# A change to a kernel

A Trainium2 kernel in Tile. Each change is traced through the code before it is run; then its result is given, and at the end why.

## The inputs

From the reference program:

~~~python
D_MODEL = 1024
BATCH = 1
SEQ = 512
DEPTH = 2
HEAD_DIM = 64
N_SLOTS = 8
DILATED_GROUPS = ((128, 1), (512, 4), (2048, 16))
N_GROUPS = len(DILATED_GROUPS)
HALF_SPAN = 64
BLK = 64
ATT_WIDTH = N_SLOTS * HEAD_DIM
QKV_WIDTH = N_GROUPS * 3 * ATT_WIDTH
ALIBI_MAX = 8.0
POOL_WINDOWS = (2, 4, 8, 16)
POOL_GROUP = 128
POOL_WIDTH = len(POOL_WINDOWS) * POOL_GROUP
IN_WIDTH = QKV_WIDTH + POOL_WIDTH + 2 * D_MODEL
D_FF = -(-8 * D_MODEL // (3 * 256)) * 256
ALPHA = (2 * DEPTH) ** 0.25
BETA = (8 * DEPTH) ** -0.25
LN_EPS = 1e-5
N_MOD = 6
kernel_name = "hybrid_dilated_attn_pool_deepnorm_adaln"
_drawn_inputs = setup_inputs
def setup_inputs(seed: int = 0) -> dict:
    key = jax.random.key(seed)
    ks = jax.random.split(key, 20)
    f32 = jnp.float32
    nrm = lambda k, shape, s: jax.random.normal(k, shape, f32) * s
    L = DEPTH
    return {
        "x": nrm(ks[0], (BATCH, SEQ, D_MODEL), 1.0),
        "c": nrm(ks[1], (BATCH, D_MODEL), 1.0),
        "w_ada": nrm(ks[2], (L, D_MODEL, N_MOD * D_MODEL), 0.2 * D_MODEL ** -0.5),
        "b_ada": nrm(ks[3], (L, N_MOD * D_MODEL), 0.01),
        "w_in": nrm(ks[4], (L, D_MODEL, IN_WIDTH), D_MODEL ** -0.5),
        "w_pool_mix": nrm(ks[5], (L, len(POOL_WINDOWS), POOL_GROUP, POOL_GROUP), POOL_GROUP ** -0.5),
        "pool_scale": 1.0 + nrm(ks[6], (L, POOL_WIDTH), 0.1),
        "w_att_out": nrm(ks[7], (L, ATT_WIDTH, D_MODEL), ATT_WIDTH ** -0.5),
        "w_pool_out": nrm(ks[8], (L, POOL_WIDTH, D_MODEL), POOL_WIDTH ** -0.5),
        "w_o": nrm(ks[9], (L, D_MODEL, D_MODEL), BETA * D_MODEL ** -0.5),
        "ln1_g": 1.0 + nrm(ks[10], (L, D_MODEL), 0.05),
        "ln1_b": nrm(ks[11], (L, D_MODEL), 0.02),
        "w_ffn_in": nrm(ks[12], (L, D_MODEL, 2 * D_FF), D_MODEL ** -0.5),
        "w_ffn_out": nrm(ks[13], (L, D_FF, D_MODEL), BETA * D_FF ** -0.5),
        "ln2_g": 1.0 + nrm(ks[14], (L, D_MODEL), 0.05),
        "ln2_b": nrm(ks[15], (L, D_MODEL), 0.02),
    }
def setup_inputs(seed=0):
    import zlib
    import numpy as np
    out = dict(_drawn_inputs(seed))
    spreads = {}
    factors = {'b_ada': 6.908}
    for name, (base, spread) in spreads.items():
        noise = np.random.default_rng([zlib.crc32(name.encode()), seed]).standard_normal(out[name].shape)
        drawn = base * np.exp(spread * noise) if base else spread * noise
        out[name] = __import__('jax').numpy.asarray(drawn.astype(out[name].dtype))
    for name, factor in factors.items():
        out[name] = (out[name] * factor).astype(out[name].dtype)
    return out
~~~

## The kernel

This version passes the check below.

~~~python
import math
from contextlib import ExitStack
import numpy as np
import concourse.bacc as bacc
import concourse.bass as bass
import concourse.tile as tile
from concourse import mybir
from concourse._compat import with_exitstack
from concourse.bass_utils import run_bass_kernel_spmd
F32 = mybir.dt.float32
F32R = mybir.dt.float32r
AF = mybir.ActivationFunctionType
ALU = mybir.AluOpType
D = 1024
S = 512
L = 2
HD = 64
NH = 8
NG = 3
RATES = (1, 4, 16)
SPAN = 64
ATT = NH * HD
WINDOWS = (2, 4, 8, 16)
DFF = 2816
P = 128
KD = D // P
KF = DFF // P
NT = S // P
ALPHA = (2 * L) ** 0.25
EPS = 1e-5
NEG = -1e30
NRES = 5
TAIL_MIX = "g0x8 g1 c0 g1x2 c0x4 g1x5 g2 c1 g2 c1x2 c0 c1 g2 c0 c1 g2x5 c0x2 c1 c2 c1 g3 c0 g3 c1 c2 g3 c2 hx2 g3 h c2 c1 c2 g3 c1 g3x2 h g3 c3x3 h nx2 c2 c3 h c2 c3 c2x2 nx5 c2 nx2 c3 n c3x3 nx2 c3"
TAIL_FFN = "g0 h g1 g0x3 h g0 c0 g2 c0 h c0 g1 h g1x3 g2 c0 c1 g2 c1 g3x2 c1 g2 c0 g2 c1 c0 hx2 c2 h g3 c0x2 g3x2 c0x2 h c2x2 nx2 c1x2 c2x2 nx2 c2 c1 c3 c1x2 c3x2 c1 c3 n c3 c2x3 n c2 nx3 c3 n c3x4 nx6"
TAIL_END = "g0x5 c0x2 g1x5 c0x2 c1x2 g2x5 c1x2 c2x2 e3 c2x2 c3x4"
NBR = 3
NW = 8
def slope(g, h):
    return 2.0 ** (-8.0 * (8 * g + h + 1) / 24.0)
class Net:
    def __init__(self, ctx, tc, a):
        self.tc = tc
        self.nc = tc.nc
        self.a = a
        pool = lambda name, bufs, **k: ctx.enter_context(tc.tile_pool(name=name, bufs=bufs, **k))
        self.cst = pool("cst", 1)
        self.sb = pool("sb", 1)
        self.ps = pool("ps", 1, space=bass.MemoryType.PSUM)
        self.dr = pool("dr", 1, space=bass.MemoryType.DRAM)
        self.n = 0
        self.plan = self.chunks()
        self.raws, self.ready = {}, {}
        self.pos = 0
        self.attn, self.ada, self.later = [], [], []
        self.gate = [[] for _ in range(2 * L)]
        self.scaled = set()
    def chunks(self):
        a, out = self.a, []
        res = lambda k: "w" if k < 4 else "g"
        for l in range(L):
            out += [(a["w_in"][l, k], res(k) if l == 0 else res(7 - k), -1) for k in range(KD)]
            out += [(a["w_in"][l, k], "w") for k in range(8, 12)]
            out += [(a["w_in"][l, k], "w") for k in range(36, 40)]
            out += [(a["w_in"][l, k], "w") for k in range(12, 36)]
            for m in range(8):
                if m % 2 == 0:
                    out.append((a["w_pool_out"][l, m // 2], "w"))
                out.append((a["w_in"][l, 48 + m], "w"))
            for m in range(8):
                if m % 2 == 0:
                    out.append((a["w_att_out"][l, m // 2], "w"))
                out.append((a["w_in"][l, 40 + m], "w"))
            out += [(a["w_o"][l, k], "w" if 3 <= k < 7 else "g", 2 * l) for k in range(KD)]
            out += [(a["w_ffn_in"][l, m], "w" if m < 4 or m >= 2 * NBR else "g", -1 if m < 2 * NBR else None) for m in range(2 * KF)]
            out += [(a["w_ffn_out"][l, k], res(k - KF + NRES) if k >= KF - NRES else "w", 2 * l + 1) for k in range(KF)]
        return out
    def prefetch(self, loads, splits, scales=None):
        n = len(self.plan)
        scales = max(splits, scales or splits)
        loads = max(loads, scales)
        info = lambda i: (self.plan[i] + (None,))[2]
        for i in range(min(n, self.pos + loads)):
            if i not in self.raws and i not in self.ready:
                self.raws[i] = self.chunk(self.plan[i][0])
        for i in range(min(n, self.pos + scales)):
            if i in self.raws and i not in self.scaled and info(i) is not None and info(i) >= 0:
                assert not self.ada
                self.scaled.add(i)
                self.nc.gpsimd.tensor_mul(self.raws[i], self.raws[i], self.gate[info(i)][0])
        for i in range(min(n, self.pos + splits)):
            if i not in self.ready:
                raw = self.raws.pop(i)
                if self.plan[i][1] == "w":
                    hi, lo = (self.t("w", [P, D], F32R, NW) for _ in range(2))
                else:
                    hi, lo = self.g([P, D], F32R), self.g([P, D], F32R)
                self.split(hi, lo, raw, info(i) == -1)
                self.ready[i] = (hi, lo)
    def weights(self, loads=7, splits=3):
        self.prefetch(max(loads, 1), max(splits, 1), loads - 1)
        w = self.ready[self.pos]
        self.ready[self.pos] = True
        self.pos += 1
        return w
    def defer(self, n, fn):
        self.later.append([n, fn])
    def slot(self):
        due, keep = [], []
        for e in self.later:
            e[0] -= 1
            (due if e[0] <= 0 else keep).append(e)
        self.later = keep
        for e in due:
            e[1]()
        self.attn = [g for g in self.attn if next(g, True) is None]
        while self.ada:
            if next(self.ada[0], True) is None:
                break
            self.ada.pop(0)
    def drain(self):
        while self.later or self.attn or self.ada:
            self.slot()
    def name(self, s):
        self.n += 1
        return f"{s}_{self.n}"
    def t(self, tag, shape, dt, bufs):
        return self.sb.tile(shape, dt, tag=tag, name=self.name(tag), bufs=bufs)
    def g(self, shape=(P, 2, S), dt=F32):
        return self.t("g", list(shape), dt, 24)
    def bank(self, tag="mm"):
        return self.ps.tile([P, S], F32, tag=tag, name=self.name(tag), bufs={"mm": 4, "s": 2, "pt": 2}[tag])
    def consts(self):
        nc, a = self.nc, self.a
        self.ident = self.cst.tile([P, P], F32, name="ident")
        self.eps = self.cst.tile([P, 1], F32, name="eps")
        self.silc = self.cst.tile([P, D], F32, name="silc")
        self.tab = self.cst.tile([P, 4, 256], F32, name="tab")
        self.qsc = self.cst.tile([P, 8], F32, name="qsc")
        self.edge = self.cst.tile([P, 4, 2, 8], F32, name="edge")
        self.bcol = self.cst.tile([P, L, 48], F32, name="bcol")
        self.pcol = self.cst.tile([P, L, 4], F32, name="pcol")
        self.mod = self.cst.tile([P, L, 48], F32, name="modc")
        one = self.cst.tile([P, P], F32, name="one")
        row = self.g([1, D])
        nc.vector.memset(self.eps, EPS)
        nc.vector.memset(one, 1.0)
        nc.scalar.dma_start(out=row, in_=a["c"])
        nc.gpsimd.dma_start(out=self.ident, in_=a["k_ident"])
        nc.gpsimd.dma_start(out=self.bcol, in_=a["b_col"])
        b1 = self.bcol[:, :, 0:32].rearrange("p l (k e) -> p l k e", e=2)[:, :, :, 1]
        for b in (b1, self.bcol[:, :, 32:48]):
            nc.gpsimd.tensor_scalar(b, b, 1.0, None, op0=ALU.add)
        nc.scalar.activation(row, row, AF.Silu)
        nc.scalar.activation(self.t("nm", [P, 1], F32, 4), self.eps, AF.Sqrt)
        self.one = one
        self.sbank = [self.bank() for _ in range(2)]
        for hf in range(2):
            nc.tensor.matmul(self.sbank[hf], lhsT=one[0:1], rhs=row[:, hf * S : hf * S + S], start=True, stop=True)
    def warm(self, n):
        for _ in range(n):
            self.nc.tensor.matmul(self.bank()[:, 0:P], lhsT=self.one, rhs=self.one, start=True, stop=True)
    def more_consts(self):
        nc, a = self.nc, self.a
        nc.gpsimd.dma_start(out=self.qsc, in_=a["k_qsc"])
        nc.gpsimd.dma_start(out=self.tab, in_=a["k_tab"])
        nc.gpsimd.dma_start(out=self.edge, in_=a["k_edge"])
        nc.gpsimd.dma_start(out=self.pcol, in_=a["p_col"])
    def chunk(self, src):
        raw = self.t("raw", [P, D], F32, 6)
        self.nc.sync.dma_start(out=raw, in_=src)
        return raw
    def split(self, dst_hi, dst_lo, src, pool=False):
        self.nc.scalar.copy(dst_hi, src)
        (self.nc.gpsimd if pool else self.nc.vector).tensor_sub(dst_lo, src, dst_hi.bitcast(F32))
    def ada_load(self, l, m):
        return self.chunk(self.a["w_ada"][l, m])
    def ada_part(self, l, m, raw):
        self.nc.vector.scalar_tensor_tensor(raw, raw, 1.0, self.silc, op0=ALU.mult, op1=ALU.mult, accum_out=self.mod[:, l, m : m + 1])
    def ada_bias(self, l, m, n):
        c = slice(m, m + n)
        self.nc.vector.tensor_add(self.mod[:, l, c], self.mod[:, l, c], self.bcol[:, l, c])
    def ada_run(self, lc, mc, lg, mg, out):
        nc = self.nc
        cols = [(lc, mc + i) for i in range(16)] if lc < L else []
        jobs = cols + [(lg, mg + i) for i in range(KD)]
        raws = {}
        for i in range(len(jobs) + 1):
            if i < len(jobs):
                raws[i] = self.ada_load(*jobs[i])
            if i >= 1:
                self.ada_part(*jobs[i - 1], raws.pop(i - 1))
            if i and i == len(cols):
                self.ada_bias(lc, mc, 16)
            yield
        self.ada_bias(lg, mg, KD)
        yield
        yield
        pt = self.bank("pt")
        nc.tensor.transpose(pt[0:KD, 0:P], self.mod[:, lg, mg : mg + KD], self.ident)
        gr = self.t("gr", [KD, P], F32, 1)
        nc.vector.tensor_copy(gr, pt[0:KD, 0:P])
        d = self.dr.tile([1, D], F32, tag="dg", name=self.name("dg"), bufs=2)
        nc.gpsimd.dma_start(out=d.rearrange("o (k p) -> (o k) p", k=KD), in_=gr)
        row = self.g([P, D])
        nc.gpsimd.dma_start(out=row, in_=d.broadcast_to([P, D]))
        out.append(row)
    def mm3(self, out, whi, wlo, xhi, xlo, first, last):
        mm = self.nc.tensor.matmul
        mm(out, lhsT=whi, rhs=xhi, start=first, stop=False)
        mm(out, lhsT=whi, rhs=xlo, start=False, stop=False)
        mm(out, lhsT=wlo, rhs=xhi, start=False, stop=last)
    def proj(self, out, w, x, ks, woff=0, cols=slice(None), ends=None):
        hi, lo = w
        a, b = ends or (ks[0], ks[-1])
        for k in ks:
            o = woff + k * P
            xk = x(k)
            self.mm3(out[:, cols], hi[:, o : o + P], lo[:, o : o + P], xk[:, 0, cols], xk[:, 1, cols], k == a, k == b)
    def rstd(self, ss, n=1, scale=1.0 / D):
        nc = self.nc
        r = self.t("rs", [P, n], F32, 4)
        ve = self.t("ve", [P, n], F32, 4)
        tmp = self.t("nt", [P, n], F32, 4)
        nc.scalar.activation(r, ss, AF.Sqrt, bias=self.eps, scale=scale)
        nc.vector.tensor_scalar(ve, ss, -0.5 * scale, -0.5 * EPS, op0=ALU.mult, op1=ALU.add)
        nc.vector.reciprocal(r, r)
        if n == 1:
            nc.vector.scalar_tensor_tensor(tmp, r, ve, r, op0=ALU.mult, op1=ALU.mult)
        else:
            nc.vector.tensor_mul(tmp, r, ve)
            nc.vector.tensor_mul(tmp, tmp, r)
        nc.vector.scalar_tensor_tensor(r, tmp, 1.5, r, op0=ALU.add, op1=ALU.mult)
        return r
    def new_h(self):
        self.hA = [self.t("h", [P, 4, 2, S], F32R, 2) for _ in range(2)]
    def h(self, k):
        return self.hA[k // 4][:, k % 4]
    def h_turn(self, hn):
        nc = self.nc
        pbs = []
        for b in range(2):
            pb = self.bank("s")
            for i in range(4):
                k = 4 * b + i
                nc.tensor.transpose(pb[:, i * P : i * P + P], hn[:, k * P : k * P + P], self.ident)
            pbs.append(pb)
        return pbs
    def first_h(self):
        nc = self.nc
        xin = self.a["x"].rearrange("(r i) d -> r i d", r=NT)
        xs = [self.g([P, D]) for _ in range(NT)]
        for t in range(NT):
            nc.sync.dma_start(out=xs[t], in_=xin[t])
        hnT = [self.g([P, 2, S]) for _ in range(4)]
        hs = [self.g([P, D]) for _ in range(NT)]
        self.araw = {}
        self.first_ada(0, 0)
        self.prefetch(1, 0)
        self.first_ada(1, 0)
        mv = self.t("mv4", [P, NT, 2], F32, 1)
        nm = self.t("nm4", [P, NT], F32, 1)
        rs = {}
        def stat(t):
            st = self.t("bst", [P, 2, 6], F32, 2)
            for i in range(2):
                nc.vector.bn_stats(out=st[:, i, :], in_=xs[t][:, i * S : i * S + S])
            nc.vector.bn_aggr(out=mv[:, t], in_=st)
        def stat_act(t):
            ns = self.t("nm", [P, 1], F32, 4)
            nc.scalar.activation(hs[t], xs[t], AF.Identity, scale=1.0 / D, accum_out=mv[:, t, 0:1])
            nc.scalar.activation(ns, mv[:, t, 0:1], AF.Copy, scale=-(D ** -0.5))
            nc.scalar.activation(hs[t], xs[t], AF.Square, bias=ns, scale=D ** -0.5, accum_out=mv[:, t, 1:2])
        def root(t):
            nc.vector.tensor_scalar(nm[:, t : t + 2], mv[:, t : t + 2, 0], -1.0, None, op0=ALU.mult)
            rs[t // 2] = self.rstd(mv[:, t : t + 2, 1], 2, 1.0)
        def norm(t, eng):
            r = rs[t // 2][:, t % 2 : t % 2 + 1]
            eng.tensor_scalar(hs[t], xs[t], nm[:, t : t + 1], r, op0=ALU.add, op1=ALU.mult)
        late = []
        def turn(t, rest=()):
            for b in range(2):
                pb = self.bank("pt" if b else "s")
                for i in range(4):
                    k = 4 * b + i
                    nc.tensor.transpose(pb[:, i * P : i * P + P], hs[t][:, k * P : k * P + P], self.ident)
                for i in range(2):
                    o = hnT[2 * b + i][:, :, t * P : t * P + P]
                    s = pb[:, i * 2 * P : (i + 1) * 2 * P].rearrange("p (a n) -> p a n", a=2)
                    if (b, i) in rest:
                        late.append((o, s))
                    else:
                        nc.scalar.copy(o, s)
        def silc(hf):
            nc.scalar.copy(self.silc[:, hf * S : hf * S + S], self.sbank[hf])
        stat(0)
        stat(1)
        root(0)
        norm(0, nc.gpsimd)
        norm(1, nc.gpsimd)
        stat_act(2)
        silc(0)
        stat(3)
        root(2)
        silc(1)
        norm(2, nc.vector)
        norm(3, nc.gpsimd)
        turn(0)
        turn(1)
        self.ada_part(0, 0, self.araw[0][0])
        self.ada_part(0, 1, self.araw[0][1])
        self.ada_bias(0, 0, 2)
        turn(2)
        turn(3, ((0, 1), (1, 0), (1, 1)))
        self.warm(9)
        self.prefetch(1, 1)
        return hnT, late
    def first_ada(self, k, stage):
        if stage == 0:
            self.araw[k] = [self.ada_load(0, 2 * k + c) for c in range(2)]
        else:
            for c in range(2):
                self.ada_part(0, 2 * k + c, self.araw[k][c])
            self.ada_bias(0, 2 * k, 2)
    def first_h_tile(self, hnT, k, late=()):
        nc = self.nc
        hh = self.h(k)
        src = hnT[k // 2][:, k % 2, :]
        nc.vector.tensor_scalar(src, src, self.mod[:, 0, 2 * k + 1 : 2 * k + 2], self.mod[:, 0, 2 * k : 2 * k + 1], op0=ALU.mult, op1=ALU.add)
        nc.scalar.copy(hh[:, 0, :], src)
        for o, i in late:
            nc.vector.tensor_copy(o, i)
        nc.vector.tensor_sub(hh[:, 1, :], src, hh[:, 0, :].bitcast(F32))
    def values(self, l, hnT, late=()):
        nc = self.nc
        self.vb = [self.g([P, 2, S]) for _ in range(NT)]
        w, pv = {}, {}
        def part(k, p, g, steps=(0, 1, 2)):
            hh, tk, c = self.h(k), slice(p * P, p * P + P), slice(g * S, g * S + S)
            for i in steps:
                hi, wi = ((0, 0), (1, 0), (0, 1))[i]
                nc.tensor.matmul(pv[p, g], lhsT=hh[:, hi, tk], rhs=w[k][wi][:, c], start=k == 0 and i == 0, stop=k == KD - 1 and i == 2)
        def done(p, g):
            if (p + g) % 2:
                nc.vector.tensor_copy(self.vb[p][:, g, :], pv[p, g])
            else:
                nc.scalar.copy(self.vb[p][:, g, :], pv[p, g])
        if hnT is not None:
            first = [(p, g) for g in range(2) for p in range(NT)][:7]
            for (p, g), tag in zip(first, ["mm"] * 4 + ["s"] * 2 + ["pt"]):
                pv[p, g] = self.bank(tag)
            self.first_h_tile(hnT, 0, late)
            self.first_ada(1, 1)
            for k in range(KD):
                w[k] = self.weights(2, 2 if k + 1 < KD else 1)
                if k + 2 < KD:
                    self.first_ada(k + 2, 0)
                for i in range(3):
                    for p, g in first:
                        part(k, p, g, (i,))
                    if i == 0 and k + 1 < KD:
                        self.first_h_tile(hnT, k + 1)
                if k + 2 < KD:
                    self.first_ada(k + 2, 1)
            for p, g in first:
                done(p, g)
            rest = [(3, 1)]
        else:
            rest = [(p, g) for p in range(NT) for g in range(2)]
        for p, g in rest:
            pv[p, g] = self.bank("pt" if p in (0, 3) else "mm")
            for k in range(KD):
                if k not in w:
                    w[k] = self.weights(4, 1)
                part(k, p, g)
                if hnT is None and k % 4 == 3:
                    yield
            if (p, g) == (3, 1):
                self.prefetch(4, 2)
            done(p, g)
        self.vs = [self.g([P, 2, S]) for _ in range(3)]
        def shifted(j, vp):
            for b, tag in enumerate(("s", "pt")):
                sh = range(4) if b == 0 else range(4, 5)
                pt = self.bank(tag)
                for i, s in enumerate(sh):
                    nc.tensor.transpose(pt[:, i * P : i * P + P], vp[:, s].rearrange("d u c -> d (u c)"), self.ident)
                for i, s in enumerate(sh):
                    o = self.vs[s // 2][:, s % 2, j * P : j * P + P]
                    if i % 2:
                        nc.scalar.copy(o, pt[:, i * P : i * P + P])
                    else:
                        nc.vector.tensor_copy(o, pt[:, i * P : i * P + P])
        for j in range(4):
            self.slot()
            pb = self.bank()
            self.proj(pb, self.weights(), self.h, range(KD))
            self.defer(2, lambda j=j, vp=self.padded(pb): shifted(j, vp))
    def padded(self, pb):
        nc = self.nc
        vp = self.t("kp", [P, 5, 8, 16], F32, 5)
        src = pb.rearrange("d (c u t) -> d t u c", c=16, u=8)
        nc.gpsimd.memset(vp[:, 0, 0:4], 0.0)
        nc.gpsimd.memset(vp[:, 4, 4:8], 0.0)
        nc.scalar.copy(vp[:, 0:4, 4:8], src[:, :, 0:4])
        nc.vector.tensor_copy(vp[:, 1:5, 0:4], src[:, :, 4:8])
        return vp
    def stacked(self, full, his, los):
        nc = self.nc
        sides = (slice(0, 64), slice(64, 128))
        for h, hs in enumerate(sides):
            nc.scalar.copy(his[h][hs], full[hs])
        for h, hs in enumerate(sides):
            nc.vector.tensor_sub(los[h], full[hs], his[h][hs].bitcast(F32))
    def key_tiles(self, pb):
        full = self.padded(pb)
        ks = [self.t("kp", [P, 5, 8, 16], F32R, 5) for _ in range(4)]
        self.stacked(full, ks, (ks[2][0:64], ks[3][64:128]))
        for k in (ks[0], ks[2]):
            self.nc.gpsimd.tensor_copy(k[64:128], k[0:64].bitcast(F32))
        for k in (ks[1], ks[3]):
            self.nc.gpsimd.tensor_copy(k[0:64], k[64:128].bitcast(F32))
        return ks
    def query_tiles(self, pb, j):
        full = self.t("q0", [P, S], F32, 2)
        o = full.rearrange("d (t c) -> d t c", t=4)
        self.nc.scalar.activation(o, pb.rearrange("d (c t) -> d t c", t=4), AF.Copy, scale=self.qsc[:, j : j + 1])
        q = self.g([P, 2, S], F32R)
        self.stacked(full, (q[:, 0], q[:, 1]), (q[64:128, 0], q[0:64, 1]))
        return q
    def pair_queries(self, pb, sc):
        q = self.g([P, 2, S], F32R)
        self.nc.scalar.activation(q[:, 0], pb, AF.Copy, scale=sc)
        self.nc.vector.scalar_tensor_tensor(q[:, 1], pb, sc, q[:, 0].bitcast(F32), op0=ALU.mult, op1=ALU.subtract)
        return q
    def pair_keys(self, pb):
        nc = self.nc
        ks = [self.g([P, NT, 2, P], F32R) for _ in range(2)]
        src = pb.rearrange("d (t k) -> d t k", t=NT)
        sides = (slice(0, 64), slice(64, 128))
        for k in ks:
            for h, hs in enumerate(sides):
                nc.gpsimd.memset(k[hs, :, 1 - h].bitcast(F32), 0.0)
        for h, hs in enumerate(sides):
            nc.scalar.copy(ks[0][hs, :, h], src[hs])
        for h, hs in enumerate(sides):
            nc.vector.tensor_sub(ks[1][hs, :, h], src[hs], ks[0][hs, :, h].bitcast(F32))
        return ks
    def qk(self, l, j):
        out = {}
        for nm in ("q0", "k0", "q1", "k1", "q2", "k2"):
            self.slot()
            pb = self.bank()
            self.proj(pb, self.weights(), self.h, range(KD))
            if nm == "k0":
                out[nm] = self.key_tiles(pb)
            elif nm == "q0":
                out[nm] = self.query_tiles(pb, j)
            elif nm[0] == "q":
                out[nm] = self.pair_queries(pb, self.qsc[:, 4 + j : 5 + j])
            else:
                out[nm] = self.pair_keys(pb)
        return out
    def attention(self, j, x, res):
        nc = self.nc
        st = self.t("st", [P, 2, 4, 2, 2], F32, 2)
        sta = self.t("sta", [P, 4, 2, 2], F32, 2)
        pr, ptr, pvs = {}, {}, {}
        def scores(blk):
            s, tt = divmod(blk, 2)
            pr[blk] = self.g([P, 2, 2, 256])
            sc = [self.bank("s") for _ in range(2)]
            for ti in range(2):
                t = 2 * tt + ti
                tk = slice(t * P, t * P + P)
                mm = nc.tensor.matmul
                for h in range(2):
                    if s == 0:
                        o = sc[h][:, ti * 256 : ti * 256 + 256]
                        q, ks = x["q0"][:, h, tk], x["k0"]
                        k = lambda z: z[:, t : t + 2].rearrange("d b u c -> d (b u c)")
                        mm(o, lhsT=q, rhs=k(ks[h]), start=True, stop=False)
                        mm(o, lhsT=q, rhs=k(ks[2 + h]), start=False, stop=True)
                    else:
                        o = sc[ti][:, h * 256 : h * 256 + 256]
                        q, ks = x[f"q{h + 1}"], x[f"k{h + 1}"]
                        k = lambda z: z[:, t].rearrange("d h k -> d (h k)")
                        self.mm3(o, q[:, 0, tk], q[:, 1, tk], k(ks[0]), k(ks[1]), True, True)
            for ti in range(2):
                t = 2 * tt + ti
                for h in range(2):
                    o = pr[blk][:, h, ti]
                    if s == 0:
                        tb, acc = (0 if t == 0 else 2 if t == 3 else 1), sta[:, t, h]
                        i0, i1, o2 = sc[h][:, ti * 256 : ti * 256 + 256], self.tab[:, tb], o
                    else:
                        acc = st[:, 1, t, h]
                        i0 = sc[ti].rearrange("q (g h k) -> q h g k", g=2, h=2)[:, h]
                        i1, o2 = (z.rearrange("q (g k) -> q g k", g=2) for z in (self.tab[:, 3], o))
                    nc.vector.tensor_tensor_reduce(
                        out=o2, in0=i0, in1=i1, op0=ALU.add, op1=ALU.min,
                        scale=-slope(s, 2 * j + h), scalar=3e38, accum_out=acc[:, 0:1],
                    )
                    nc.scalar.activation(o, o, AF.Exp, bias=acc[:, 0:1], scale=-1.0, accum_out=acc[:, 1:2])
        def transposes(blk):
            ptr[blk] = self.g([P, 2, S])
            if blk < 2:
                for h in range(2):
                    pt = self.bank("pt")
                    for ti in range(2):
                        for b in range(2):
                            c = (2 * ti + b) * P
                            nc.tensor.transpose(pt[:, c : c + P], pr[blk][:, h, ti, b * P : b * P + P], self.ident)
                    if h:
                        nc.vector.tensor_copy(ptr[blk][:, h], pt)
                    else:
                        nc.scalar.copy(ptr[blk][:, h], pt)
            else:
                pt = self.bank("pt")
                for h in range(2):
                    for ti in range(2):
                        c = (2 * h + ti) * P
                        nc.tensor.transpose(pt[:, c : c + P], pr[blk][:, h, ti, 0:P], self.ident)
                o = ptr[blk].rearrange("k h (t b q) -> k (h t) b q", t=2, b=2)
                i = pr[blk].rearrange("q h t (b k) -> q (h t) b k", b=2)
                nc.vector.transpose(o[:, :, 1], i[:, :, 1])
                nc.scalar.copy(o[:, :, 0], pt.rearrange("k (a q) -> k a q", a=4))
        def values(blk):
            s, tt = divmod(blk, 2)
            if tt == 0:
                pvs[s] = self.bank()
            pv = pvs[s]
            for ti in range(2):
                t = 2 * tt + ti
                for b in range(2):
                    for h in range(2):
                        hd = (2 * j + h) * HD
                        c = (2 * ti + b) * P
                        rhs = ptr[blk][:, h, c : c + P]
                        if s == 0:
                            o = pv[64 * h : 64 * h + 64].rearrange("d (c t) -> d t c", t=4)[:, t]
                            v = self.vs[(t + b) // 2][:, (t + b) % 2, hd : hd + HD]
                        else:
                            o = pv[64 * h : 64 * h + 64, t * P : t * P + P]
                            v = self.vb[t][:, b, hd : hd + HD]
                        nc.tensor.matmul(o, lhsT=v, rhs=rhs, start=b == 0, stop=b == 1)
        def exchange():
            d1 = self.dr.tile([P, 16], F32, tag="d1", name=self.name("d1"), bufs=2)
            nc.gpsimd.dma_start(out=d1, in_=sta.rearrange("q t h e -> q (t h e)"))
            nc.gpsimd.dma_start(out=st[:, 0].rearrange("q p h e -> q p (h e)"), in_=d1.rearrange("(p c) (t e) -> (c t) p e", p=4, t=4))
        wt = self.t("wt", [P, 2, 2, 4], F32, 2)
        def weigh():
            nmn = self.t("nmn", [P, 4, 2], F32, 2)
            es = self.t("es", [P, 2, 2, 4], F32, 2)
            z = self.t("z1", [P, 2, 4], F32, 2)
            nc.vector.tensor_tensor(nmn, st[:, 0, :, :, 0], st[:, 1, :, :, 0], op=ALU.min)
            for s in range(2):
                nc.vector.tensor_sub(wt[:, s], nmn.rearrange("q p h -> q h p"), st[:, s, :, :, 0].rearrange("q p h -> q h p"))
            nc.scalar.activation(wt, wt, AF.Exp)
            for s in range(2):
                nc.vector.tensor_mul(es[:, s], wt[:, s], st[:, s, :, :, 1].rearrange("q p h -> q h p"))
            nc.vector.tensor_add(z, es[:, 0], es[:, 1])
            nc.vector.reciprocal(z, z)
            for s in range(2):
                nc.vector.tensor_mul(wt[:, s], wt[:, s], z)
        def spread():
            pt = self.bank("pt")
            nc.tensor.transpose(pt[0:16, 0:P], wt.rearrange("q s h p -> q (s h p)"), self.ident)
            wr = self.t("wr", [16, P], F32, 2)
            nc.vector.tensor_copy(wr, pt[0:16, 0:P])
            d2 = self.dr.tile([2, 2, S], F32, tag="d2", name=self.name("d2"), bufs=2)
            nc.gpsimd.dma_start(out=d2.rearrange("s h (p i) -> (s h p) i", p=4), in_=wr)
            wb = self.g([P, 2, S])
            for h in range(2):
                nc.gpsimd.dma_start(out=wb[64 * h : 64 * h + 64], in_=d2[:, h][None].broadcast_to([64, 2, S]))
            return wb
        def combine(wb):
            for s in range(2):
                nc.vector.tensor_mul(wb[:, s], pvs[s], wb[:, s])
            nc.vector.tensor_add(wb[:, 0], wb[:, 0], wb[:, 1])
            at = self.g([P, 2, S], F32R)
            self.split(at[:, 0], at[:, 1], wb[:, 0])
            res.append(at)
        for i in range(4):
            if i >= 1:
                transposes(i - 1)
            scores(i)
            if i == 2:
                exchange()
            if i == 3:
                values(0)
                values(1)
            yield
        transposes(3)
        weigh()
        yield
        values(2)
        values(3)
        wb = spread()
        yield
        yield
        combine(wb)
    def pooling(self, l, res):
        nc = self.nc
        mix = self.t("q0", [P, 4, P], F32, 2)
        nc.gpsimd.dma_start(out=mix, in_=self.a["w_mix"][l])
        mw = self.g([P, 2, 4, P], F32R)
        self.split(mw[:, 0], mw[:, 1], mix)
        def mixed(g, pp):
            pm = self.bank()
            self.mm3(pm, mw[:, 0, g], mw[:, 1, g], pp[:, 0], pp[:, 1], True, True)
            po = self.g([P, 2, S], F32R)
            sc = self.pcol[:, l, g : g + 1]
            nc.scalar.activation(po[:, 0], pm, AF.Copy, scale=sc)
            nc.vector.scalar_tensor_tensor(po[:, 1], pm, sc, po[:, 0].bitcast(F32), op0=ALU.mult, op1=ALU.subtract)
            res.append(po)
        for g, win in enumerate(WINDOWS):
            self.slot()
            pb = self.bank()
            self.proj(pb, self.weights(), self.h, range(KD))
            E = S + 16
            u = self.g([P, D])
            nc.gpsimd.memset(u[:, 0:8], 0.0)
            nc.gpsimd.memset(u[:, 8 + S : E], 0.0)
            nat = lambda z, p: z.rearrange("c (t u s p) -> c p s t u", t=4, u=8, s=4)[:, p]
            cls = lambda z, p: z.rearrange("c (p s u t) -> c p s t u", p=4, s=4, u=8)[:, p]
            for p in range(4):
                nc.scalar.copy(nat(u[:, 8 : 8 + S], p), cls(pb, p))
            cur = self.g([P, D])
            nc.vector.tensor_add(cur[:, 1:E], u[:, 0 : E - 1], u[:, 1:E])
            lo, hi, sft = 1, E, 1
            for i in range(g):
                nb = self.g([P, D])
                lo, hi = lo + sft, hi - sft
                nc.vector.tensor_add(nb[:, lo:hi], cur[:, lo - sft : hi - sft], cur[:, lo + sft : hi + sft])
                cur = nb
                sft *= 2
            for i in range(2):
                o = cur[:, 8:16] if i == 0 else cur[:, S : S + 8]
                nc.vector.tensor_mul(o, o, self.edge[:, g, i])
            v = u[:, 8 : 8 + S]
            nc.vector.scalar_tensor_tensor(v, cur[:, 8 : 8 + S], 1.0 / win, v, op0=ALU.mult, op1=ALU.subtract)
            pp = self.g([P, 2, S], F32R)
            def parts(cur=cur, v=v, pp=pp, nat=nat, cls=cls):
                for p in range(4):
                    nc.scalar.copy(cls(cur[:, 0:S], p), nat(v, p))
                self.split(pp[:, 0], pp[:, 1], cur[:, 0:S])
            self.defer(1, parts)
            self.defer(3, lambda g=g, pp=pp: mixed(g, pp))
    def gates(self, l, pooled):
        nc = self.nc
        ty = []
        for m in range(8):
            self.slot()
            if m % 2 == 0:
                wp = self.weights()
                tm = self.g([P, 2, S])
                ty += [tm[:, 0], tm[:, 1]]
            pg = self.bank()
            self.proj(pg, self.weights(), self.h, range(KD))
            nc.scalar.activation(ty[m], pg, AF.Sigmoid)
            py = self.bank()
            self.proj(py, wp, lambda k: pooled[k], range(4), woff=(m % 2) * S)
            nc.vector.tensor_mul(ty[m], ty[m], py)
        return ty
    def merge(self, l, att, ty):
        nc = self.nc
        out = []
        for m in range(8):
            self.slot()
            if m % 2 == 0:
                wa = self.weights()
                sg = self.g([P, 2, S])
            pg = self.bank()
            self.proj(pg, self.weights(), self.h, range(KD))
            s = sg[:, m % 2]
            nc.scalar.activation(s, pg, AF.Sigmoid)
            if m == 7:
                self.prefetch(7, 6)
            py = self.bank()
            self.proj(py, wa, lambda k: att[k], range(4), woff=(m % 2) * S)
            nc.vector.tensor_mul(s, s, py)
            nc.vector.tensor_add(s, s, ty[m])
            mg = self.g([P, 2, S], F32R)
            self.split(mg[:, 0], mg[:, 1], s)
            out.append(mg)
        self.drain()
        return out
    def tail(self, src, nres, rows, xsrc, xdst, nxt, script, calls):
        nc = self.nc
        K = len(src)
        tags = ("s", "s", "pt", "pt", "mm", "mm", "mm", "mm")
        acc = [[self.bank(tags[2 * t + hf]) for hf in range(2)] for t in range(NT)]
        def gemm(t, k, w, hfs=(0, 1)):
            hi, lo = w
            tk = slice(t * P, t * P + P)
            mm = nc.tensor.matmul
            for part, ws in ((0, (hi, lo)), (1, (hi,))):
                for wi, wx in enumerate(ws):
                    for hf in hfs:
                        mm(acc[t][hf], lhsT=src[k][:, part, tk], rhs=wx[:, hf * S : hf * S + S],
                               start=k == 0 and part == 0 and wi == 0, stop=k == K - 1 and part == 1)
        for k in range(K - nres):
            w = self.weights()
            for t in range(NT):
                gemm(t, k, w)
        g, b = rows()
        res = {k: self.weights(4, 1) for k in range(K - nres, K)}
        nc.scalar.activation(self.t("nm", [P, 1], F32, 4), self.eps, AF.Sqrt)
        chains, at = {}, [K - nres] * NT
        for tok in script.split():
            tok, n = (tok.split("x") + ["1"])[:2]
            for i in range(int(n)):
                if tok[0] in calls:
                    calls[tok[0]]()
                elif tok[0] == "c":
                    next(chains[int(tok[1])], None)
                else:
                    t = int(tok[1])
                    if t not in chains:
                        x = self.g([P, D])
                        nc.gpsimd.dma_start(out=x, in_=xsrc(t))
                        chains[t] = self.chain(t, acc[t], x, g, b, xdst(t), nxt)
                    if tok[0] == "e":
                        for hf in range(2):
                            for k in range(K - nres, K):
                                gemm(t, k, res[k], (hf,))
                    else:
                        gemm(t, at[t], res[at[t]])
                        at[t] += 1
    def chain(self, t, acc, x, g, b, dst, nxt):
        nc = self.nc
        z, hn = self.g([P, D]), self.g([P, D])
        sm = self.t("sm", [P, 2], F32, 4)
        half = [slice(hf * S, hf * S + S) for hf in range(2)]
        for hf, c in enumerate(half):
            nc.vector.scalar_tensor_tensor(z[:, c], x[:, c], ALPHA, acc[hf], op0=ALU.mult, op1=ALU.add, accum_out=sm[:, hf : hf + 1])
        nm = self.t("nm", [P, 1], F32, 4)
        ss = self.t("ss", [P, 1], F32, 4)
        nc.vector.tensor_scalar(nm, sm[:, 0:1], sm[:, 1:2], -1.0 / D, op0=ALU.add, op1=ALU.mult)
        nc.scalar.activation(hn, z, AF.Square, bias=nm, scale=1.0, accum_out=ss)
        yield
        nc.vector.scalar_tensor_tensor(x, z, nm, g, op0=ALU.add, op1=ALU.mult)
        yield
        r = self.rstd(ss)
        yield
        if nxt is None:
            for c in half:
                nc.vector.scalar_tensor_tensor(z[:, c], x[:, c], r, b[:, c], op0=ALU.mult, op1=ALU.add)
                nc.sync.dma_start(out=dst[:, c], in_=z[:, c])
            return
        sm2 = self.t("sm", [P, 2], F32, 4)
        nc.vector.scalar_tensor_tensor(z, x, r, b, op0=ALU.mult, op1=ALU.add, accum_out=sm2[:, 0:1])
        nc.gpsimd.dma_start(out=dst, in_=z)
        nm = self.t("nm", [P, 1], F32, 4)
        ss = self.t("ss", [P, 1], F32, 4)
        nc.vector.tensor_scalar(nm, sm2[:, 0:1], -1.0 / D, None, op0=ALU.mult)
        nc.scalar.activation(hn, z, AF.Square, bias=nm, scale=1.0, accum_out=ss)
        yield
        r = self.rstd(ss)
        nc.vector.tensor_mul(nm, nm, r)
        nc.scalar.activation(hn, z, AF.Identity, bias=nm, scale=r)
        yield
        pbs = self.h_turn(hn)
        yield
        tmp = [self.t("q0", [P, 4, P], F32, 2) for _ in range(2)]
        l, which = nxt
        for q in range(2):
            for i in range(4):
                m = 16 * which + 8 * q + 2 * i
                sh, sc = self.mod[:, l, m : m + 1], self.mod[:, l, m + 1 : m + 2]
                nc.vector.tensor_scalar(tmp[q][:, i, :], pbs[q][:, i * P : i * P + P], sc, sh, op0=ALU.mult, op1=ALU.add)
            nc.scalar.copy(self.hA[q][:, :, 0, t * P : t * P + P], tmp[q])
            yield
        for q in range(2):
            hh = self.hA[q][:, :, :, t * P : t * P + P]
            nc.vector.tensor_sub(hh[:, :, 1], tmp[q], hh[:, :, 0].bitcast(F32))
            yield
    def rows(self, l, i):
        nc = self.nc
        g = self.g([P, D])
        b = self.g([P, D])
        nc.gpsimd.dma_start(out=g, in_=self.a[f"ln{i}_g"][l : l + 1, :].broadcast_to([P, D]))
        nc.gpsimd.dma_start(out=b, in_=self.a[f"ln{i}_b"][l : l + 1, :].broadcast_to([P, D]))
        return g, b
    def ffn_in(self, l, br):
        nc = self.nc
        gt = [None] * KF
        def fin(m, pa, pb):
            tmp = self.g([P, 2, S])
            nc.scalar.activation(tmp[:, 0], pa, AF.Silu)
            nc.vector.tensor_mul(tmp[:, 1], tmp[:, 0], pb)
            gt[m] = self.g([P, 2, S], F32R)
            self.split(gt[m][:, 0], gt[m][:, 1], tmp[:, 1])
        for i in range(2 * NBR):
            self.proj(br[i][1], br[i][0], self.h, range(KD), cols=slice(256, 512))
            if i % 2:
                self.prefetch(4, (i + 1) // 2)
                fin(i // 2, br[i - 1][1], br[i][1])
        for m in range(NBR, KF):
            pq = []
            for i in range(2):
                self.slot()
                pb = self.bank()
                self.proj(pb, self.weights(), self.h, range(KD))
                pq.append(pb)
            fin(m, *pq)
        return gt
    def run(self):
        a = self.a
        self.consts()
        xs = [self.dr.tile([NT, P, D], F32, name=f"xs{i}") for i in range(3)]
        xin = a["x"].rearrange("(r i) d -> r i d", r=NT)
        xout = a["out"].rearrange("(r i) d -> r i d", r=NT)
        xsrc = [lambda t: xin[t]] + [lambda t, s=s: s[t] for s in xs]
        xdst = [lambda t, s=s: s[t] for s in xs] + [lambda t: xout[t]]
        hnT, late = self.first_h()
        self.new_h()
        for l in range(L):
            if l == 0:
                for _ in self.values(0, hnT, late):
                    pass
                self.more_consts()
            else:
                for _ in vals:
                    pass
            pooled, att = [], []
            self.pooling(l, pooled)
            self.ada.append(self.ada_run(l, 16, l, 32, self.gate[2 * l]))
            for j in range(4):
                x = self.qk(l, j)
                self.attn.append(self.attention(j, x, att))
            ty = self.gates(l, pooled)
            merged = self.merge(l, att, ty)
            self.new_h()
            br = []
            def bridge():
                for i in range(2 * NBR):
                    pb = self.bank("mm" if i >= 2 else "pt")
                    for ks in (range(4), range(4, 8)):
                        self.proj(pb, br[i][0], self.h, ks, cols=slice(0, 256), ends=(0, 7))
                        if ks[-1] == 7:
                            br[i] = (br[i][0], pb)
                        yield
            pre = bridge()
            calls = {"h": lambda: br.append((self.weights(4, 1), None)), "n": lambda: next(pre)}
            self.tail(merged, KD, lambda: self.rows(l, 1), xsrc[2 * l], xdst[2 * l], (l, 1), TAIL_MIX, calls)
            self.ada.append(self.ada_run(l + 1, 0, l, 40, self.gate[2 * l + 1]))
            gt = self.ffn_in(l, br)
            self.drain()
            if l + 1 < L:
                self.new_h()
            ahead = iter(range(1, 20))
            more = l + 1 < L
            vals = self.values(l + 1, None) if more else None
            calls = {"h": lambda: self.prefetch(4, min(8, next(ahead))), "n": lambda: next(vals)}
            self.tail(gt, NRES, lambda: self.rows(l, 2), xsrc[2 * l + 1], xdst[2 * l + 1],
                      (l + 1, 0) if more else None, TAIL_FFN if more else TAIL_END, calls)
@with_exitstack
def encoder(ctx: ExitStack, tc: tile.TileContext, a):
    with tc.manual_schedule():
        Net(ctx, tc, a).run()
def constants():
    ident = np.eye(P, dtype=np.float32)
    tab = np.zeros((4, P, 256), np.float32)
    row, col = np.arange(P)[:, None], np.arange(256)[None, :]
    for v, t in enumerate((0, 1, 3)):
        qt = 128 * t + 16 * (row % 8) + 4 * (row // 8 % 4) + row // 32
        kt = 128 * t - 64 + 16 * (col // 16) + 4 * (col % 4) + col // 4 % 4
        d = np.abs(kt - qt)
        ok = (d <= SPAN) & (kt >= 0) & (kt < S)
        tab[v] = np.where(ok, -d, NEG)
    step = lambda z: 32 * (z % 4) + 4 * (z // 4 % 8) + z // 32 % 4
    d = np.abs(step(col) - step(row))
    r21 = slope(2, 0) / slope(1, 0)
    tab[3] = np.where(col < 128, np.where(d <= SPAN, -4.0 * d, NEG), np.where(d % 4 == 0, -4.0 * r21 * d, NEG))
    qsc = np.zeros((P, 8), np.float32)
    for s in range(2):
        for j in range(4):
            for h in range(2):
                qsc[64 * h : 64 * h + 64, 4 * s + j] = HD**-0.5 / slope(s, 2 * j + h)
    edge = np.ones((4, 2, 8), np.float32)
    t = np.arange(S)
    for g, w in enumerate(WINDOWS):
        cnt = np.clip(t + w // 2, 0, S) - np.clip(t - w // 2, 0, S)
        edge[g, 0], edge[g, 1] = w / cnt[:8], w / cnt[-8:]
    c = np.ascontiguousarray
    return {
        "k_ident": ident,
        "k_tab": c(tab.transpose(1, 0, 2)),
        "k_qsc": qsc,
        "k_edge": c(np.broadcast_to(edge, (P, 4, 2, 8))),
    }
def layout(i):
    c = np.ascontiguousarray
    i = {k: np.asarray(v) for k, v in i.items()}
    w_in = i["w_in"]
    tile_m = lambda w: w.reshape(L, KD, P, -1, P).transpose(0, 3, 2, 1, 4).reshape(L, -1, P, D)
    qkv = w_in[:, :, : 9 * ATT].reshape(L, D, NG, 3, 4, P)
    v12 = qkv[:, :, 1:, 2].reshape(L, KD, P, 2 * ATT)
    v0 = tile_m(c(qkv[:, :, 0, 2]).reshape(L, D, ATT))
    qk = tile_m(c(qkv[:, :, :, :2].transpose(0, 1, 4, 2, 3, 5)).reshape(L, D, 24 * P))
    rest = tile_m(w_in[:, :, 9 * ATT :])
    out_w = lambda w: w.reshape(L, 4, P, 4, 2, P).transpose(0, 3, 2, 4, 1, 5).reshape(L, 4, P, D)
    f = i["w_ffn_in"].reshape(L, D, 2, KF, P).transpose(0, 1, 3, 2, 4).reshape(L, D, 2 * DFF)
    ada = i["w_ada"].reshape(L, D, 6, KD, P).transpose(0, 2, 3, 4, 1)
    cols = ada[:, [0, 1, 3, 4]].reshape(L, 2, 2, KD, P, D).transpose(0, 1, 3, 2, 4, 5)
    ada = np.concatenate([cols.reshape(L, 32, P, D), ada[:, [2, 5]].reshape(L, 16, P, D)], axis=1)
    b_ada = i["b_ada"].reshape(L, 6, KD, P)
    b_col = b_ada[:, [0, 1, 3, 4]].reshape(L, 2, 2, KD, P).transpose(0, 1, 3, 2, 4).reshape(L, 32, P)
    b_col = np.concatenate([b_col, b_ada[:, [2, 5]].reshape(L, 16, P)], axis=1).transpose(2, 0, 1)
    return {
        "x": c(i["x"].reshape(4, 8, 4, 4, D).transpose(3, 2, 1, 0, 4).reshape(S, D)),
        "c": c(i["c"].reshape(1, D)),
        "w_ada": c(ada),
        "b_col": c(b_col),
        "w_in": c(np.concatenate([v12, v0, qk, rest], axis=1)),
        "w_mix": c(i["w_pool_mix"].transpose(0, 2, 1, 3)),
        "p_col": c(i["pool_scale"].reshape(L, 4, P).transpose(2, 0, 1)),
        "w_att_out": c(out_w(i["w_att_out"])),
        "w_pool_out": c(out_w(i["w_pool_out"])),
        "w_o": c(i["w_o"].reshape(L, KD, P, D)),
        "ln1_g": c(i["ln1_g"]),
        "ln1_b": c(i["ln1_b"]),
        "w_ffn_in": c(tile_m(f)),
        "w_ffn_out": c(i["w_ffn_out"].reshape(L, KF, P, D)),
        "ln2_g": c(i["ln2_g"]),
        "ln2_b": c(i["ln2_b"]),
        **constants(),
    }
def kernel(**inputs):
    arrays = layout(inputs)
    nc = bacc.Bacc("TRN2", target_bir_lowering=False, num_devices=1, dynamic_dma_scratch_size=8192)
    a = {}
    for n, v in arrays.items():
        a[n] = nc.dram_tensor(n, v.shape, mybir.dt.from_np(v.dtype), kind="ExternalInput").ap()
    a["out"] = nc.dram_tensor("out", (S, D), F32, kind="ExternalOutput").ap()
    with tile.TileContext(nc) as tc:
        encoder(tc, a)
    r = run_bass_kernel_spmd(nc, [arrays], core_ids=[0])
    return np.ascontiguousarray(r.results[0]["out"].reshape(4, 4, 8, 4, D).transpose(3, 2, 1, 0, 4)).reshape(1, S, D)
~~~

## The check

Each version is built for the chip and then run in the instruction-level simulator with its race detector on. The run must end, and the outputs must be finite and agree with the reference within bounds. A version can fail by a data race, a semaphore race, a deadlock, NaN or inf, wrong values, a read of memory that it has not written, or a refusal by the build. The simulator fills memory that was never written with NaN and refuses most reads of bytes that still belong to an earlier tile. Tile gives a tile its slot at its first write; tiles of one tag take their slots in the order in which the code first writes them, while other ready work may be reordered; a deadlock over slots is found when the kernel is built. The race detector takes semaphore waits and drains, with what follows from them, as order. Queue order serves between TensorE's matmuls and transposes, except in the row-tile case below; on another engine it does not order a compute instruction's write after an earlier compute instruction's read, whatever the distance. It also counts as data races, when nothing orders them, two engines on one PSUM bank and 32-partition quadrant, reads included; two matmuls from different row tiles of one tiling mode into one bank and quadrant; and two Pool instructions in which different Q7 cores both read or both write the same 16 partitions, the cores being counted from each operand's start partition. A wait on an engine's compute instruction covers its earlier compute instructions. Most reads of SBUF or PSUM bytes last written under another tensor's name are refused, padding included.

## Change 1, to the kernel above

~~~diff
--- before.py
+++ after.py
@@ -112,7 +112,7 @@
         self.later = keep
         for e in due:
             e[1]()
-        self.attn = [g for g in self.attn if next(g, True) is None]
+        self.attn = [g for g in self.attn[::-1] if next(g, True) is None][::-1]
         while self.ada:
             if next(self.ada[0], True) is None:
                 break
@@ -140,7 +140,7 @@
         self.bcol = self.cst.tile([P, L, 48], F32, name="bcol")
         self.pcol = self.cst.tile([P, L, 4], F32, name="pcol")
         self.mod = self.cst.tile([P, L, 48], F32, name="modc")
-        one = self.cst.tile([P, P], F32, name="one")
+        one = self.cst.tile([P, P + 48], F32, name="one")[:, 0:P]
         row = self.g([1, D])
         nc.vector.memset(self.eps, EPS)
         nc.vector.memset(one, 1.0)
@@ -257,7 +257,7 @@
         self.first_ada(0, 0)
         self.prefetch(1, 0)
         self.first_ada(1, 0)
-        mv = self.t("mv4", [P, NT, 2], F32, 1)
+        mv = self.t("mv4", [P, 80 + 2 * NT], F32, 1)[:, 0 : 2 * NT].rearrange("p (t e) -> p t e", e=2)
         nm = self.t("nm4", [P, NT], F32, 1)
         rs = {}
         def stat(t):
~~~

### Trace

1. The hunks.
   - `slot()`: the generators in `self.attn` are stepped newest first, and the kept list is turned back to age order. It touches the issue order of attention work, tag `g` (24 slots), banks `s`, `pt`, `mm`, and the list `att`.
   - `consts()`: `one` becomes a `[P, 176]` tile of which columns 0:128 are used.
   - `first_h()`: `mv` becomes columns 0:8 of an 88-column tile, viewed as `p t e`.

2. When do two generators overlap? Steps of `attention`: 1 `scores(0)`; 2 `transposes(0)`, `scores(1)`; 3 `transposes(1)`, `scores(2)`, `exchange`; 4 `transposes(2)`, `scores(3)`, `values(0)`, `values(1)`; 5 `transposes(3)`, `weigh`; 6 `values(2)`, `values(3)`, `spread`; 7 nothing; 8 `combine`. `qk` calls `slot()` six times, so generator j+1 takes steps 1 and 2 in the slots of j's steps 7 and 8. Step 7 is empty, so only one slot per pair is reordered: `transposes(0)` and `scores(1)` of j+1 now precede `combine` of j.

3. Does `att` change order? `res.append(at)` runs at step 8. Generator 0 appends at slot 2 of `qk(2)`, generator 1 at slot 2 of `qk(3)`, generator 2 at gates m=1, generator 3 at gates m=7. The appends stay 0, 1, 2, 3. The outer `[::-1]` restores age order, and a finished generator is dropped as before, since `next(g, True)` gives True for it. Closed.

4. Can the reordering exhaust `g`? The worst case is generator 2's `combine` at gates m=1. Live beforehand: `vb` 4, `vs` 3, `pooled` 4, `att` 2, `wb` of generator 2, seven tiles of x for generator 3 (q0, q1, q2, k1 two, k2 two), `pr[0]`, and `tm`: 23. The gate row comes only at the 28th slot (gates m=3), and the weights near here are all `"w"`.
   - Old order: `at` 24, `wb` freed 23, `ptr[0]` 24, `pr[0]` freed 23, then `pr[1]`.
   - New order: `ptr[0]` 24, `pr[0]` freed 23, `pr[1]` 24, `at` 25?

5. Step 4's last figure needs correcting. `scores(1)` is the last reader of `x["q0"]`, because `s, tt = divmod(blk, 2)` gives s=1 from block 2. All its matmuls into bank `s` precede the first `tensor_tensor_reduce` writing `pr[1]`. A slot is taken at first write, so q0 can go before it: 23 becomes 22, `pr[1]` makes 23, `at` makes 24, and freeing `wb` leaves 23. It fits exactly, and every release needed is by an earlier instruction.

6. Other overlaps: generator 0's `combine` has 7 + 4 + 0 + 1 + 7 + 1 plus q0 of the next x = 21; generator 1's has 22. Both lie below 23. Layer 1 has the same structure; its earlier ada row was consumed before the feed-forward output, and the tail's tiles are finished. Closed.

7. PSUM: `pvs[0]` and `pvs[1]` hold two of four `mm` banks until `combine`. The work moved ahead takes only `s` and `pt`; j+1 takes its own `mm` banks at steps 4 and 6. No wait of the moved work points at `combine`. `st`, `sta` and `wt` have two slots for two generators; `weigh` and `spread` of j were issued earlier. Tile derives the waits from the new order, so shared banks stay ordered.

8. `one`: `memset(one, 1.0)` writes 0:128 under that tile's name. Readers are `one[0:1]` (a [1, 128] stationary operand) and `self.one` in `warm`, both inside it. Columns 128:176 are never read. Partition 0 start and unit step are unchanged.

9. `mv`: `mv[:, t]` covers columns 2t and 2t+1, last 6 and 7. `bn_aggr` fills tiles 0, 1, 3; `stat_act(2)` fills both entries of tile 2 before `root(2)`. `root` reads `mv[:, t : t + 2, 0]`, stride 2, as before. The extra 80 columns are unread.

10. Space, bytes per partition with 32-byte padding. Constants: 512 + 32 + 4096 + 4096 + 32 + 256 + 384 + 32 + 384 + 704 = 10528. Large tags: g 98304, raw 24576, w 32768, h 32768, kp 12800, q0 4096 = 205312. Small: st 256, sta 128, wt 128, nmn 64, es 128, z1 64, wr 1024, gr 512, six column tags 768, mv4 352, nm4 32, bst 128 = 3584. Total 219424. The Trainium skill's SBUF page gives 224 KiB active less the DMA scratch; with `dynamic_dma_scratch_size=8192` that is about 221,000. About 1,600 bytes remain; growth was 512.

11. Weighing: no fault was found. The riskiest access is the first write of `at` after `pr[1]`, closed by q0's last read in `scores(1)`, leaving exactly 24 tiles. The remaining doubts are that full tag and the margin of about 1,600 bytes. The forecast is a pass.

Verdict before the run: it passes the check (chance of passing: 88 in 100).

### Result

The version passed the check. It also gave the right result on a Trainium2 chip.

## Why change 1 passed

A near version deadlocked:

~~~text
DeadlockException: Deadlock detected!
Tile raw_518_2938 (needed by I-2939, InstDMACopy from kernel.py::170) is waiting for a slot of tag 'raw' of pool 'sb' (bufs=6); all of that tag's slots are held by raw_459_2588, raw_470_2651, raw_475_2659, raw_487_2743, raw_498_2828, raw_503_2836.
[cut]
~~~

From that version to this one:

~~~diff
--- before.py
+++ after.py
@@ -579,6 +579,6 @@
             nc.vector.tensor_add(wb[:, 0], wb[:, 0], wb[:, 1])
             at = self.g([P, 2, S], F32R)
-            nc.scalar.copy(at[:, 0], wb[:, 0])
-            return at
+            self.split(at[:, 0], at[:, 1], wb[:, 0])
+            res.append(at)
         for i in range(4):
             if i >= 1:
@@ -599,8 +599,5 @@
         yield
         yield
-        at = combine(wb)
-        yield
-        nc.vector.tensor_sub(at[:, 1], wb[:, 0], at[:, 0].bitcast(F32))
-        res.append(at)
+        combine(wb)
     def pooling(self, l, res):
         nc = self.nc
~~~

The reversed `slot()` puts generator j+1's work ahead of j's `combine`. The danger is tag `g`, with 24 slots. After layer 0's gates m=1, code order holds `vb` 4, `vs` 3, `pooled` 4, `att` 3, generator 3's `q1`, `q2`, `k1`, `k2` 6, `ptr[0]`, `pr[1]`, `tm`: 23. `self.split(at[:, 0], at[:, 1], wb[:, 0])` followed at once by `res.append(at)` has freed `wb`. At m=2 `ptr[1]` makes 24, `transposes(1)` on TensorE frees `pr[1]`, and `pr[2]` makes 24 again. The second `tm` then waits, but TensorE can run on through `scores(3)` and free generator 3's `q1`, `q2`, `k1`, `k2`.

The near version put a `yield` before `nc.vector.tensor_sub(at[:, 1], wb[:, 0], ...)`, so `wb` stays live: 24 after m=1. At m=2 the reversed order issues generator 3's `scores(2)` first. Its VectorE write of `pr[2]` needs a 25th slot. That `wb` is freed only by the subtraction behind it on VectorE, and `ptr[0]` only by `values(0)`, behind `transposes(2)`, which needs `pr[2]`.

The message names `raw`, not `g`. Likely the six held raws wait for consumers behind that stall. The slot limit comes from the code (24 in `g()`); the deadlock from the message.

The trace in hindsight. Step 5 decided it for `at`: `q0` is freed before `pr[1]`, `at` is the 24th tile, and `wb` then goes.

Step 4 is false in "The worst case is generator 2's `combine`". One slot later code-order demand is higher: 23 after m=1, `ptr[1]` for `pr[1]`, `pr[2]` 24, second `tm` 25. That excess is met by TensorE running ahead to `scores(3)`, the last reader of generator 3's `q1`, `q2`, `k1` and `k2`, which the trace never examined, so its "fits exactly" covers `at` alone.

The sums in steps 6 and 10 recount correctly (21, 22, 219424). Step 6 is false in "its earlier ada row was consumed before the feed-forward output": `prefetch` multiplies the `w_ffn_out` chunks by that row until the tail's `weights()` call for k = 16, so the row is consumed during the feed-forward output, which is still before layer 1's attention. The result settles the two doubts of step 11, the full tag and the space margin, and the chip run gave the right result.

To carry over. When generators sharing a slot pool are stepped in another order, count the pool one slot past the reordered step too. For each first write over the limit, check that the release does not sit behind it on the same engine, nor behind work on another engine that needs it.
